# A change to a kernel

A Trainium2 kernel in raw Bass. Each change is traced through the code before it is run; then its result is given, and at the end why.

## The inputs

From the reference program:

~~~python
D_MODEL = 1024
BATCH = 1
SEQ = 512
DEPTH = 2
N_MIXERS = 2
HEAD_DIM = 64
N_HEADS = D_MODEL // HEAD_DIM
RWKV_DECAY_LORA = 64
RWKV_AAA_LORA = 64
RWKV_GATE_LORA = 128
RWKV_GN_EPS = 64e-5
MOBA_BLOCK = 256
MOBA_TOPK = 3
Q_CHUNK = 128
ROPE_THETA = 10000.0
MEM_TOKENS = 256
MEM_HEADS = 4
MEM_HEAD_DIM = D_MODEL // MEM_HEADS
MOE_GROUPS = 4
MOE_EXPERTS_PER_GROUP = 8
MOE_EXPERTS = MOE_GROUPS * MOE_EXPERTS_PER_GROUP
MOE_TOPK = 2
MOE_FF = D_MODEL // 2
MOE_ROW_BLOCK = 128
RMS_EPS = 1e-6
NEG_INF = -1e30
N_RWKV_LAYERS = (DEPTH + N_MIXERS - 1) // N_MIXERS
N_MOBA_LAYERS = DEPTH // N_MIXERS
kernel_name = "hybrid_rwkv7_moba_memxattn_hmoe"
F32 = jnp.float32
_drawn_inputs = setup_inputs
def setup_inputs(seed: int = 0) -> dict:
    key = jax.random.key(seed)
    ks = iter(jax.random.split(key, 40))
    D = D_MODEL
    def nrm(shape, scale):
        return jax.random.normal(next(ks), shape, F32) * scale
    def gain(shape):
        return 1.0 + nrm(shape, 0.05)
    NR, NM = N_RWKV_LAYERS, N_MOBA_LAYERS
    return {
        "x": nrm((BATCH, SEQ, D), 1.0),
        "mem": nrm((BATCH, MEM_TOKENS, D), 1.0),
        "positions": jnp.tile(jnp.arange(SEQ, dtype=jnp.int32)[None, :], (BATCH, 1)),
        "ln_mix": gain((DEPTH, D)),
        "ln_mem": gain((DEPTH, D)),
        "ln_memkv": gain((DEPTH, D)),
        "ln_ffn": gain((DEPTH, D)),
        "rw_mu": jax.random.uniform(next(ks), (NR, 6, D), F32),
        "rw_w0": nrm((NR, D), 0.5),
        "rw_w1": nrm((NR, D, RWKV_DECAY_LORA), D ** -0.5),
        "rw_w2": nrm((NR, RWKV_DECAY_LORA, D), 0.1 * RWKV_DECAY_LORA ** -0.5),
        "rw_a0": nrm((NR, D), 0.3),
        "rw_a1": nrm((NR, D, RWKV_AAA_LORA), D ** -0.5),
        "rw_a2": nrm((NR, RWKV_AAA_LORA, D), 0.1 * RWKV_AAA_LORA ** -0.5),
        "rw_g1": nrm((NR, D, RWKV_GATE_LORA), D ** -0.5),
        "rw_g2": nrm((NR, RWKV_GATE_LORA, D), RWKV_GATE_LORA ** -0.5),
        "rw_kk": 0.85 + nrm((NR, D), 0.05),
        "rw_ka": 1.0 + nrm((NR, D), 0.05),
        "rw_rk": nrm((NR, N_HEADS, HEAD_DIM), 0.3),
        "rw_wrkv": nrm((NR, 3, D, D), D ** -0.5),
        "rw_lnx_g": gain((NR, D)),
        "rw_lnx_b": nrm((NR, D), 0.01),
        "rw_wo": nrm((NR, D, D), D ** -0.5),
        "mb_wqkv": nrm((NM, D, 3 * D), D ** -0.5),
        "mb_wo": nrm((NM, D, D), D ** -0.5),
        "mx_wq": nrm((DEPTH, D, D), D ** -0.5),
        "mx_wkv": nrm((DEPTH, D, 2 * D), D ** -0.5),
        "mx_wo": nrm((DEPTH, D, D), D ** -0.5),
        "moe_wg": nrm((DEPTH, D, MOE_GROUPS), D ** -0.5),
        "moe_bg": nrm((DEPTH, MOE_GROUPS), 0.01),
        "moe_we": nrm((DEPTH, D, MOE_EXPERTS), D ** -0.5),
        "moe_be": nrm((DEPTH, MOE_EXPERTS), 0.01),
        "moe_w1": nrm((DEPTH, MOE_EXPERTS, D, MOE_FF), D ** -0.5),
        "moe_w3": nrm((DEPTH, MOE_EXPERTS, D, MOE_FF), D ** -0.5),
        "moe_w2": nrm((DEPTH, MOE_EXPERTS, MOE_FF, D), MOE_FF ** -0.5),
        "ln_f": gain((D,)),
    }
def setup_inputs(seed=0):
    import zlib
    import numpy as np
    out = dict(_drawn_inputs(seed))
    spreads = {}
    factors = {'ln_mem': 2.837, 'rw_w1': 3.755, 'rw_lnx_b': 2.853, 'moe_bg': 2.751, 'moe_be': 2.787}
    for name, (base, spread) in spreads.items():
        noise = np.random.default_rng([zlib.crc32(name.encode()), seed]).standard_normal(out[name].shape)
        drawn = base * np.exp(spread * noise) if base else spread * noise
        out[name] = __import__('jax').numpy.asarray(drawn.astype(out[name].dtype))
    for name, factor in factors.items():
        out[name] = (out[name] * factor).astype(out[name].dtype)
    return out
~~~

## The kernel

This version passes the check below. Parts that the changes do not touch are left out, as marked.

~~~python
import math
import concourse.bass as bass
import numpy as np
from concourse import mybir
from contextlib import ExitStack, nullcontext
F32 = mybir.dt.float32
F32R = mybir.dt.float32r
I32 = mybir.dt.int32
ALU = mybir.AluOpType
ACT = mybir.ActivationFunctionType
AX = mybir.AxisListType.X
P = 128
T, C, M = 512, 1024, 256
KT, TT, MT = C // P, T // P, M // P
# ... lines 15 to 18 left out
HB = 512
XH, XD = 4, 256
# ... lines 21 to 33 left out
PI_BELOW = 3.1415925
LN = ["ln_mix0", "ln_mix1", "ln_mem0", "ln_mem1", "ln_kv0", "ln_kv1"]
# ... lines 36 to 43 stand in the diff
    o = [("params",)]
    norm = lambda n: [("norm", n, k) for k in range(KT)]
    both = lambda s: [(s, half, t) for half in range(2) for t in range(TT)]
    per = lambda s, *a: [(s, *a, k) for k in range(KT)]
    seven = lambda *s: [(*s, m, i) for m in PRODUCTS for i in range(2)]
    o += norm(0) + [("sel",)] + seven("r") + seven("k")
# ... lines 50 to 56 left out
    o += [("gn_t", p, half) for p in range(PAIRS) for half in range(2)] + seven("rwkv_out")
    n = 1
    for l in range(2):
        if l == 1:
            o += mix_order() + [("mq", 1, t) for t in range(TT)] + seven("mk") + seven("mv") + per("mqT") + per("mkT")
            n += 1
            o += moba_order() + seven("moba_out")
        if l == 1:
            o += [("memT", l, i) for i in range(KT // 2)] + per("xk", l)
        o += [("xv", l, half, m) for half in range(2) for m in range(MT)] + norm(n) + seven("xq", l)
        n += 1
        o += [("xs", l, 0, i) for i in range(2)]
        for h in range(XH):
            if h + 1 < XH:
                o += [("xs", l, h + 1, i) for i in range(2)]
            o += ([("xo", l, h - 1, c) for c in range(2)] if h else []) + [("xp", l, h, m) for m in range(MT)]
        o += [("xo", l, XH - 1, c) for c in range(2)]
        o += attn_router_order(l) + [("rank", l), ("table", l)]
# ... lines 75 to 85 stand in the diff
def moba_order():
    scores = lambda p, q: [("ms", 2 * p + h, q) for h in range(2)] if p < PAIRS else []
    turned = lambda p, q: [("mp", 2 * p + h, q) for h in range(2)]
# ... lines 89 to 91 left out
    for p in range(PAIRS):
        for q in range(TT):
            o += scores(p + 1, q) + turned(p, q) + (spread(p - 1) if q == 0 else []) + (values(p - 1) if q == 1 else [])
    return o + spread(PAIRS - 1) + values(PAIRS - 1)
def chunk_steps():
# ... lines 97 to 99 left out
    pe += of(0, "gram_b", "gram_k", "turned", "y0")
    act += of(0, "decay", "growth") + of(1, "decay", "growth") + of(0, "bt", "kt", "y0")
    dve += of(0, *prep, "x0", "t0", "bn", "n", "k") + of(1, *prep)
    for c in range(CH):
        ahead = lambda *steps: of(c + 1, *steps)
        pe += of(c, "x1", "y1") + ahead("gram_b") + of(c, "x2", "y2", "t2") + ahead("gram_k")
        pe += of(c, "x3", "y3", "t3") + ahead("turned") + of(c, "x4", "y4", "t4") + ahead("y0")
# ... lines 107 to 112 left out
def trunk(nc, x_in, mem, positions, ln_mix, ln_mem, ln_memkv, ln_ffn, rw_mu, rw_w0, rw_w1, rw_w2, rw_a0, rw_a1,
# ... lines 114 to 116 left out
    with ctx:
# ... lines 118 to 124 left out
        big = sb("big", [P, 12 * C * 4])
# ... lines 126 to 131 left out
        HT = tiles(region(3), KT)
        keep = region(8)[:, 0:T]
        W = [tiles(region(4 + i), KT) for i in range(2)]
        R = [region(6 + i) for i in range(6)]
        RE = region(2)
        ident = sb("ident", [P, P])
        ones = sb("ones", [P, P])
        before = sb("before", [P, P])
# ... lines 140 to 179 left out
        lw1 = RE[:, 0:512].rearrange("p (k n) -> p k n", k=KT)
        la1 = RE[:, 512:1024].rearrange("p (k n) -> p k n", k=KT)
        lg1 = RE[:, 1024:2048].rearrange("p (k n) -> p k n", k=KT)
        lwa2 = RE[:, 2048:3072]
        lg2 = RE[:, 3072:4096]
        prow, qrow = W[0][:, 0, 0:P], W[0][:, 1, 0:P]
        filled = sem("filled")
# ... lines 187 to 192 left out
        squares_done, var_ready, std_ready, xn_ready = (sem(n) for n in
                                                        ("squares_done", "var_ready", "std_ready", "xn_ready"))
# ... lines 195 to 212 left out
        router_loaded, rows_stored, rows_cleared = (sem(n) for n in ("router_loaded", "rows_stored", "rows_cleared"))
# ... lines 214 to 225 left out
        gathers_ended, router_scaled = sem("gathers_ended"), sem("router_scaled")
        counts_in, gates_exp = sem("counts_in"), sem("gates_exp")
# ... lines 228 to 235 stand in the diff
            g = WHERE[name]
            eng.wait_ge(emptied[g % 8], g // 8 + 1)
# ... lines 238 to 276 left out
        kxTs = [r[:, 0:2048].rearrange("p (k m) -> p k m", k=KT) for r in (RE, R[1])]
# ... lines 278 to 281 left out
        oxT = tiles(R[3], KT)
# ... lines 283 to 287 left out
        pmT = [r.rearrange("p (h j q) -> p h j q", h=2, j=TT) for r in (RE, R[0])]
        ebs = [R[1][:, i * T:(i + 1) * T] for i in range(2)]
        rot = RE.rearrange("p (b s n) -> p b s n", b=4, s=2)
# ... lines 291 to 293 left out
        y = [RE[:, 2048 + b * HB:2048 + (b + 1) * HB] for b in range(2)]
# ... lines 295 to 297 left out
        wr = RE[:, 0:KT * 36].rearrange("p (k n) -> p k n", k=KT)
        br = RE[:, 288:324]
        at = [KT * 36 + 36]
        def tmp(*shape):
            size = int(np.prod(shape))
            r = RE[:, at[0]:at[0] + size]
# ... lines 304 to 307 left out
            return r.rearrange(f"p ({' '.join(names)}) -> p {' '.join(names)}", **dict(zip(names, shape)))
# ... lines 309 to 317 left out
        idx_rows, idx_y = (RE[:, 4096 - (i + 1) * NBP:4096 - i * NBP].bitcast(I32) for i in range(2))
# ... lines 319 to 322 left out
        def halves(w, last):
            for half in range(2):
                loads.append((w[:, half * HB:(half + 1) * HB].rearrange("(k p) n -> p k n", p=P), last(half)))
            PAIR.append(last(0)[:-1 if last(0)[0] in ("r", "k", "xk", "xq") else -2])
# ... lines 327 to 331 left out
        halves(rw_wo[0], tok_last("rwkv_out"))
        for l in range(2):
            if l == 1:
                for i, s in enumerate(("mq", "mk", "mv")):
                    halves(mb_wqkv[0, :, i * C:(i + 1) * C], tok_last(s))
                halves(mb_wo[0], tok_last("moba_out"))
# ... lines 338 to 340 left out
            halves(mx_wq[l], chan_last("xq", l))
            halves(mx_wo[l], tok_last("xattn_out", l))
        USE = {}
        for j, (_, last) in enumerate(loads):
            USE.setdefault(last[:-1] if last[0] in ("r", "k", "xk", "xq") else last[:-1], []).append(j)
# ... lines 346 to 352 stand in the diff
            return USE[stage + (half,)][0]
        def unstacks(eng, copy, p, half):
# ... lines 355 to 357 left out
            for hh in range(2):
                dst = HT[hh * L:(hh + 1) * L, p, half * 256:(half + 1) * 256].rearrange("p (c t) -> p c t", c=4)
# ... lines 360 to 383 left out
        def _(sp):
# ... lines 385 to 390 left out
            def load_pair(j):
                last = PAIR[j // 2 - 1] if j else None
                if last in SEVEN:
                    n = SEVEN.index(last)
                    sp.wait_ge(weight_sums, 4 * n + 4)
                    load(j, 0)
                    wait_filled(sp, last + (7, 1))
                    load(j + 1, 0)
                    wait_filled(sp, last + (5, 1))
                    load(j, 1)
                    wait_filled(sp, last + (3, 1))
# ... lines 402 to 475 left out
            for l in range(2):
# ... lines 477 to 487 left out
                else:
                    wait_filled(sp, ("xs", 0, XH - 1, 1))
# ... lines 490 to 493 left out
                wait_filled(sp, ("xo", l, XH - 1, 1))
# ... lines 495 to 509 stand in the diff
                sp.wait_ge(down_done[l], count)
                for b in range(2):
# ... lines 512 to 523 left out
        def _(pool):
# ... lines 525 to 575 left out
                pool.tensor_tensor(g_c, g_c, lnx[0], ALU.mult).then_inc(gates_done, 1)
            for i in range(GS):
# ... lines 578 to 584 stand in the diff
                pool.wait_ge(rows_cleared, 2 * (l + 1))
                pool.wait_ge(idx_ready, l + 1)
# ... lines 587 to 622 left out
        def _(act):
            A = nc.scalar.activation
# ... lines 625 to 629 left out
            def wait_x(norm, t):
                if norm == 0:
                    act.wait_ge(x_loaded, 16)
# ... lines 633 to 639 stand in the diff
                    wait_emptied(act, ("moba_out", 3, t % 2))
                else:
                    act.wait_ge(x_updated, 8 + 2 * t + 2)
            def norm_squares(norm):
                for t in range(TT):
                    wait_x(norm, t)
                    A(XN[:, t], x[:, t], ACT.Square, accum_out=ss[:, t:t + 1]).then_inc(squares_done, 1)
                act.wait_ge(var_ready, norm_turn(norm))
                A(rstd[:], ss[:], ACT.Sqrt).then_inc(std_ready, 1)
            def tile_std(norm, t):
                wait_x(norm, t)
                A(XN[:, t], x[:, t], ACT.Square, accum_out=ss[:, t:t + 1]).then_inc(squares_done, 1)
                act.wait_ge(var_ready, norm_turn(norm, t))
                A(rstd[:, t:t + 1], ss[:, t:t + 1], ACT.Sqrt).then_inc(std_ready, 1)
            def norm_out(norm, gain):
                for k in range(0, KT, 2):
                    name = ("norm", norm, k)
                    wait_filled(act, name)
                    empties(A(HT[:, k], bank(name)[:], ACT.Copy, scale=col(gain, k)), name)
# ... lines 659 to 668 left out
            def first_channels(stage, dst):
                for i in range(2):
                    name = stage + (1, i)
# ... lines 672 to 682 left out
            for p in range(KT):
                for stage, dst, c in (("decay", lam_all, 0), ("rate", ak_all, KT)):
                    wait_filled(act, (stage, p))
                    empties(A(tiles(dst, KT)[:, p], bank((stage, p))[:], ACT.Tanh, scale=0.5,
                              bias=half_w0a0[:, c + p:c + p + 1]), (stage, p))
            def stack(dst, name, half, t):
# ... lines 689 to 691 left out
                for even in range(2):
                    for hh in range(2):
                        last = A(d[hh * 64:hh * 64 + 64, 4 * half:4 * half + 4, 2 * t + even, :],
                                 src[even * 64:even * 64 + 64, :, hh, :], ACT.Copy)
                empties(last, name)
# ... lines 697 to 740 left out
            def turned_out(g, c):
                b = groups[g]
                wait_pe(act, g, c, "turned")
# ... lines 744 to 801 left out
            for l in range(2):
                if l == 1:
# ... lines 804 to 807 left out
                    for t in range(TT):
# ... lines 809 to 811 left out
                        for k in range(4):
                            ins = A(HT[:, 4 + k, t * P:(t + 1) * P], bank(name)[:, k * P:(k + 1) * P], ACT.Copy,
                                    scale=col("ln_mix1", 4 + k))
                        empties(ins, name)
                    for s, dst in (("mk", km), ("mv", vm)):
# ... lines 817 to 862 left out
                first_channels(("xq", l), qxT)
# ... lines 864 to 874 left out
                def xout(h):
                    name = ("xo", l, h, 0)
                    wait_filled(act, name)
                    empties(A(oxT[:, 2 * h], bank(name)[:], ACT.Copy), name)
                xexps(0)
                for h in range(XH):
                    if h + 1 < XH:
                        xexps(h + 1)
                    if h:
                        xout(h - 1)
                    name = ("xp", l, h, 0)
# ... lines 886 to 894 stand in the diff
                                  ACT.Copy), name)
                act.wait_ge(picks_ready, l + 1)
# ... lines 897 to 923 left out
        def _(dve):
# ... lines 925 to 930 left out
            def norm_scale(norm):
                dve.wait_ge(squares_done, 4 * norm + 4)
                V.tensor_scalar(ss[:], ss[:], 1.0 / C, RMS_EPS, ALU.mult, ALU.add).then_inc(var_ready, 1)
                dve.wait_ge(std_ready, norm_turn(norm))
                link(V.reciprocal(rstd[:], rstd[:]))
                for t in range(TT):
                    dst, src = XN[:, t], x[:, t]
                    if norm in NORM_FFN:
                        dst = dst.rearrange("p (k q) -> p k q", k=KT)
                        src = src.rearrange("p (q k) -> p k q", k=KT)
# ... lines 941 to 947 stand in the diff
            def norm_out(norm, gain):
                for k in range(1, KT, 2):
                    name = ("norm", norm, k)
                    wait_filled(dve, name)
                    empties(V.tensor_scalar(HT[:, k], bank(name)[:], col(gain, k), None, ALU.mult), name)
            def add_out(name, half, t):
                wait_filled(dve, name)
                d = x[:, t, half * HB:(half + 1) * HB]
                empties(V.tensor_tensor(d, bank(name)[:], d, ALU.add), name)
            def side_first(stage, a):
                a11, a12, a21, a22 = (a[:, 4 * h:4 * h + 4, i * 256:(i + 1) * 256] for i in range(2) for h in range(2))
                u = SUMS[stage]
                s1, s2, s3, s4 = side_of(stage)
                V.tensor_tensor(s3, a11, a21, ALU.subtract).then_inc(side_sums, 1)
                dve.wait_ge(side_sums, 4 * u + 1)
                V.tensor_tensor(s2, a22, s3, ALU.subtract).then_inc(side_sums, 1)
                dve.wait_ge(side_sums, 4 * u + 2)
            def side_last(stage, a):
                s1, s2, s3, s4 = side_of(stage)
                V.tensor_tensor(s4, a[:, 4:8, 0:256], s2, ALU.subtract).then_inc(side_sums, 1)
                V.tensor_tensor(s1, s2, a[:, 0:4, 0:256], ALU.add).then_inc(side_sums, 1)
            def t3(s):
                count = 16 * (PAIR.index(s) + 1)
# ... lines 971 to 973 left out
            def t2(s):
                n, count = SEVEN.index(s), 16 * (PAIR.index(s) + 1)
# ... lines 976 to 979 left out
            def t4(s):
                n, count = SEVEN.index(s), 16 * (PAIR.index(s) + 1)
# ... lines 982 to 985 left out
            def t1(s):
                n = SEVEN.index(s)
# ... lines 988 to 990 left out
            lo, hi = slice(0, HB), slice(HB, C)
            def ready(s, m, i):
# ... lines 993 to 1013 stand in the diff
                for i in range(2):
                    add(4, i, (2 + i, lo))
                for i in range(2):
# ... lines 1017 to 1022 stand in the diff
                cell = lambda r, c, i: dst[:, 4 * c + 2 * i:4 * c + 2 * i + 2, r * 256:(r + 1) * 256]
                def add(m, i, *parts):
                    ready(s, m, i)
                    for to, other in parts:
                        ins = V.tensor_tensor(cell(*to, i), bank(s + (m, i))[:].rearrange("p (j q) -> p j q", j=2),
                                              cell(*other, i), ALU.add)
                    empties(ins, s + (m, i))
                def pause(m):
                    if between and m in between:
                        between[m]()
                side_first(s, a)
                t3(s)
                t2(s)
                side_last(s, a)
# ... lines 1037 to 1054 left out
            def to_rows(s, dst, rotate):
                def add(m, i, *parts):
                    ready(s, m, i)
                    for (t, cols), (t_in, cols_in) in parts:
                        ins = V.tensor_tensor(dst[:, t, cols], bank(s + (m, i))[:], dst[:, t_in, cols_in], ALU.add)
                    empties(ins, s + (m, i))
# ... lines 1061 to 1066 left out
                for i in range(2):
                    wait_emptied(dve, s + (2, i))
                    add(6, i, ((i, hi), (2 + i, lo)))
                    rotate(i, 0)
                t1(s)
                for i in range(2):
                    add(4, i, ((2 + i, lo), (i, hi)))
                for i in range(2):
                    add(7, i, ((2 + i, hi), (i, hi)), same(2 + i, lo))
                for i in range(2):
                    wait_emptied(dve, s + (7, i))
                    rotate(2 + i, 0)
                    add(5, i, same(2 + i, hi), same(i, hi))
# ... lines 1080 to 1082 left out
                for i in range(2):
                    add(3, i, same(i, hi))
# ... lines 1085 to 1096 left out
            wait_filled(dve, ("norm", 0, KT - 1))
            for k in range(0, KT, 2):
                wait_emptied(dve, ("norm", 0, k))
                wait_emptied(dve, ("norm", 0, k + 1))
            dx = tiles(region(1), KT)
            V.tensor_scalar(dx[:, :, 0:1], HT[:, :, 0:1], -1.0, None, ALU.mult)
# ... lines 1103 to 1166 left out
            for even in range(2):
                for hh in range(2):
                    last = V.tensor_copy(d[hh * 64:hh * 64 + 64, :, :, even], src[even * 64:even * 64 + 64, :, :, hh])
# ... lines 1170 to 1186 left out
            def prepare(g, c):
# ... lines 1188 to 1195 left out
                if c:
                    wait_pe(dve, g, c - 1, "turned")
# ... lines 1198 to 1272 left out
                    if (2 * p + half) % 2 == 1:
                        unstacks(dve, V.tensor_copy, p, half)
# ... lines 1275 to 1281 stand in the diff
                    u = [0]
                    def turn(dst, t, half, at):
# ... lines 1284 to 1299 left out
                    for half in range(2):
# ... lines 1301 to 1308 left out
                        if half == 0:
# ... lines 1310 to 1312 left out
                            side_first(("mk",), HT)
                            side_last(("mk",), HT)
                    to_rows(("mk",), km, turn_key)
                    to_rows(("mv",), vm, lambda t, half: None)
# ... lines 1317 to 1327 left out
                    def weighted(p):
# ... lines 1329 to 1331 left out
                        empties(V.tensor_tensor(HT[:, p], bank(name)[:], ebs[p % 2], ALU.mult), name)
# ... lines 1333 to 1351 left out
                                if p:
                                    weighted(p - 1)
# ... lines 1354 to 1360 stand in the diff
                        name = ("memT", l, i)
                        wait_filled(dve, name)
# ... lines 1363 to 1374 left out
                wait_filled(dve, ("norm", NORM_MEM[l], KT - 1))
                for k in range(KT):
                    wait_emptied(dve, ("norm", NORM_MEM[l], k))
                to_channel_tiles(("xq", l), HT, qxT)
# ... lines 1379 to 1387 left out
                def xout(h):
                    name = ("xo", l, h, 1)
                    wait_filled(dve, name)
                    empties(V.tensor_copy(oxT[:, 2 * h + 1], bank(name)[:]), name)
                xmaxes(0)
                for h in range(XH):
                    if h + 1 < XH:
# ... lines 1395 to 1406 left out
                xout(XH - 1)
# ... lines 1408 to 1410 left out
                def tile_rows(t):
                    tile_rstd(NORM_FFN[l], t)
                    V.tensor_scalar(XN[:, t].rearrange("p (k q) -> p k q", k=KT), x[:, t].rearrange("p (q k) -> p k q", k=KT),
                                    rstd[:, t:t + 1], None, ALU.mult).then_inc(xn_ready, 1)
                def tile_turned(t):
                    name = ("fn", l, t, 0)
                    wait_filled(dve, name)
                    empties(V.tensor_copy(HT[:, 0:4, t * P:(t + 1) * P], bank(name)[:].rearrange("p (k q) -> p k q", k=4)), name)
                def tile_logits(t):
# ... lines 1420 to 1445 stand in the diff
                    link(V.tensor_tensor(tmp_, values, bc(best, [P, TT, width], 2), ALU.is_lt))
                    link(V.scalar_tensor_tensor(tmp_, tmp_, 1000.0, bc(iota[:, 0:width], [P, TT, width], 1), ALU.mult,
                                                ALU.add))
                    link(V.tensor_reduce(dst, tmp_, AX, ALU.min))
                dve.wait_ge(consts, 2)
# ... lines 1451 to 1457 stand in the diff
                link(V.tensor_reduce(gmax, gl, AX, ALU.max))
                first_of(gidx, gl, gmax, G, t4_)
# ... lines 1460 to 1571 left out
                def mix_turned(t):
# ... lines 1573 to 1575 left out
                    empties(V.tensor_tensor(HT[:, 0:4, t * P:(t + 1) * P], bank(name)[:].rearrange("p (k q) -> p k q", k=4),
# ... lines 1577 to 1584 left out
                for t in range(TT):
                    if t + 1 < TT:
                        combine(t + 1)
                    if l == 0:
                        tile_rstd(3, t)
                        V.tensor_scalar(XN[:, t], x[:, t], rstd[:, t:t + 1], None, ALU.mult).then_inc(xn_ready, 1)
# ... lines 1591 to 1594 left out
        def _(pe):
            nxt = [0]
            mm = nc.tensor.matmul
            def start(name):
                assert ORDER[nxt[0]] == name, (ORDER[nxt[0]], name)
                g = nxt[0]
                nxt[0] += 1
                if g >= 8:
                    pe.wait_ge(emptied[g % 8], g // 8)
                return ps[g % 8]
            def finish(ins):
                ins.then_inc(filled, 1)
            def weights(stage, half):
                j = load_index(stage, half)
                for h in range(2):
                    pe.wait_ge(w_loaded[j % 2][h], 16 * (j // 2 + 1))
                return W[j % 2]
            def transpose_norm(norm):
                for k in range(KT):
                    d = start(("norm", norm, k))
                    for t in range(TT):
                        if k == 0:
                            pe.wait_ge(xn_ready, 4 * norm + t + 1)
                        ins = nc.tensor.transpose(d[:, t * P:(t + 1) * P], XN[:, t, k * P:(k + 1) * P], ident[:])
                    finish(ins)
            def ht_ready(norm, k):
                wait_emptied(pe, ("norm", norm, k))
            def to_channels(stage, rhs, ready, n=T):
                for j in range(KT):
                    w = weights(stage, j // 4) if j % 4 == 0 else w
                    d = start(stage + (j,))
                    for k in range(KT):
                        if j == 0:
                            ready(k)
                        ins = mm(d[:, 0:n], lhsT=w[:, k, (j % 4) * P:(j % 4 + 1) * P], rhs=rhs[:, k, 0:n],
                                 start=k == 0, stop=k == KT - 1)
                    finish(ins)
            def to_tokens(stage, lhs, ready, nt=TT):
                for half in range(2):
                    w = weights(stage, half)
                    for t in range(nt):
                        d = start(stage + (half, t))
                        for k in range(KT):
                            if half == 0 and t == 0:
                                ready(k)
# ... lines 1640 to 1646 stand in the diff
                quarter = lambda r: r.rearrange("p (k n) -> p k n", k=4)
                def product(m, i, acts, w):
                    d = start(s + (m, i))
                    if s[0] in BY_CHANNEL:
                        for j in range(2):
                            at = slice((2 * i + j) * P, (2 * i + j + 1) * P)
                            for k in range(4):
                                ins = mm(d[:, j * 256:(j + 1) * 256], lhsT=quarter(w)[:, k, at], rhs=acts[:, k],
                                         start=k == 0, stop=k == 3)
                    else:
                        for k in range(4):
                            ins = mm(d[:], lhsT=acts[:, k, i * P:(i + 1) * P], rhs=quarter(w)[:, k], start=k == 0,
                                     stop=k == 3)
                    finish(ins)
                pe.wait_ge(w_loaded[0][0], count)
                for k in range(4):
                    ready(k)
                for i in range(2):
                    product(1, i, part(0, 0), b11)
                pe.wait_ge(w_loaded[0][1], count)
                for k in range(4, KT):
                    ready(k)
                for i in range(2):
                    product(2, i, part(0, 1), b21)
                pe.wait_ge(weight_sums, 4 * n + 2)
                pe.wait_ge(side_sums, 4 * u + 2)
                for i in range(2):
                    product(6, i, summed(2), b11)
                pe.wait_ge(weight_sums, 4 * n + 3)
                for i in range(2):
                    product(4, i, part(1, 1), b21)
                for i in range(2):
                    product(7, i, summed(3), b12)
                pe.wait_ge(weight_sums, 4 * n + 4)
                pe.wait_ge(side_sums, 4 * u + 4)
                for i in range(2):
# ... lines 1683 to 1688 stand in the diff
            nc.tensor.transpose(d[:, 0:48], prow[0:48, :], ident[0:48, 0:48])
            finish(nc.tensor.transpose(d[:, 48:136], qrow[0:88, :], ident[0:88, 0:88]))
# ... lines 1691 to 1695 left out
            finish(ins)
            mix_ready = lambda s: (lambda k: pe.wait_ge(mixed, s * KT + k + 1))
            xs = [tiles(R[i], KT) for i in range(3)]
            in_seven(("r",), xs[0], mix_ready(0))
            in_seven(("k",), xs[2], mix_ready(1))
            d = start(("hidden_wa",))
            pe.wait_ge(lora_loaded, 16 * 6)
            for k in range(KT):
                mix_ready(2)(k)
                mix_ready(3)(k)
                mm(d[0:64, :], lhsT=lw1[:, k], rhs=tiles(R[3], KT)[:, k], start=k == 0, stop=k == KT - 1)
                ins = mm(d[64:128, :], lhsT=la1[:, k], rhs=tiles(R[4], KT)[:, k], start=k == 0, stop=k == KT - 1)
            finish(ins)
            d = start(("hidden_g",))
            for k in range(KT):
                mix_ready(4)(k)
                ins = mm(d[:], lhsT=lg1[:, k], rhs=tiles(R[5], KT)[:, k], start=k == 0, stop=k == KT - 1)
            finish(ins)
            wait_emptied(pe, ("hidden_wa",))
            for p in range(KT):
                banks = start(("decay", p)), start(("rate", p))
                for h in range(2):
                    r = slice(h * 64, (h + 1) * 64)
                    finish(mm(banks[h][:], lhsT=lwa2[r, p * P:(p + 1) * P], rhs=hid_wa[r, :], start=True, stop=True))
            pe.wait_ge(hid_g_ready, 1)
            for half in range(2):
                for t in range(TT):
                    finish(mm(start(("gate", half, t))[:], lhsT=hid_g[:, t * P:(t + 1) * P],
                              rhs=lg2[:, half * HB:(half + 1) * HB], start=True, stop=True))
            def v_tile(half, t):
                w = weights(("v",), half)
                d = start(("v", half, t))
                for k in range(KT):
                    mix_ready(5)(k)
                    ins = mm(d[:], lhsT=tiles(RE, KT)[:, k, t * P:(t + 1) * P], rhs=w[:, k, :], start=k == 0,
                             stop=k == KT - 1)
                finish(ins)
# ... lines 1733 to 1737 left out
            for v in range(2):
                for g in range(4):
                    ins = mm(d[32 * g:32 * g + 32, :], lhsT=pick[:, v, 0], rhs=tiles(region(1), KT)[:, 2 * g + v], start=v == 0,
                             stop=v == 1)
            finish(ins)
# ... lines 1743 to 1745 left out
            for t, scaled in enumerate(KSCALES):
                if t:
                    v_tile(1, t)
                for p in scaled:
                    finish(mm(start(("kscale", p))[:], lhsT=spread_sel[p // 2 * 32:p // 2 * 32 + 32, p % 2, :],
                              rhs=krT[p // 2 * 32:p // 2 * 32 + 32, :], start=True, stop=True))
            d = start(("bonus",))
            for t in range(TT):
                for p in range(KT):
                    pe.wait_ge(prod_ready, p + 1)
                    c0 = (t * KT + p) * 2
                    ins = mm(d[:, c0:c0 + 2], lhsT=tiles(region(1), KT)[:, p, t * P:(t + 1) * P], rhs=pair_sel[:],
                             start=True, stop=True)
            finish(ins)
# ... lines 1760 to 1785 left out
            def turned(g, c):
                b = groups[g]
                wait_dve(pe, g, c, "k")
                each_head(ps[4 * g][:, 0:GP * L], L, (b["beta"], turn))
                each_head(ps[4 * g][:, GP * L:2 * GP * L], L, (b["kappa"], turn)).then_inc(pe_done[g], 1)
# ... lines 1791 to 1876 left out
            for l in range(2):
                if l == 1:
                    def mix_turned(t, banks):
                        pe.wait_ge(xn_ready, 4 * 3 + t + 1)
# ... lines 1881 to 1905 left out
                    for stage, src in (("mqT", qm), ("mkT", km)):
                        for p in range(KT):
                            d = start((stage, p))
                            for t in range(TT):
                                pe.wait_ge(rotated, (p // 4) * TT + t + 1 if stage == "mqT" else 4 * TT)
# ... lines 1911 to 1931 left out
                    def values(p):
# ... lines 1933 to 1936 left out
                        for j in range(TT):
                            for hh in range(2):
                                h = 2 * p + hh
                                ins = mm(d[hh * L:(hh + 1) * L, j * P:], lhsT=vm[:, j, h * L:(h + 1) * L],
                                         rhs=pmT[p % 2][:, hh, j, j * P:], start=j == 0, stop=j == TT - 1)
                        finish(ins)
                    def spread(p):
                        d = start(("eb", p))
                        pe.wait_ge(msum_inv, p + 1)
                        for t in range(TT):
                            for hh in range(2):
                                c0 = hh * TT + t
                                ins = mm(d[hh * L:(hh + 1) * L, t * P:(t + 1) * P],
                                         lhsT=einv[:, p % 2, c0:c0 + 1].to_broadcast([P, L]), rhs=ident[:], start=True, stop=True)
                        finish(ins)
                    for i in range(2):
                        for m in (2, 7, 5, 3):
                            wait_emptied(pe, ("mv", m, i))
# ... lines 1955 to 1967 left out
                    in_seven(("moba_out",), HT, lambda k: wait_emptied(pe, ("mo", k)))
# ... lines 1969 to 1973 left out
                in_seven(("xq", l), HT, lambda k: ht_ready(NORM_MEM[l], k))
                def xscores(h):
                    for i in range(2):
                        d = start(("xs", l, h, i))
                        if i == 0:
                            for m in ((2, 7) if h < 2 else (3, 5)):
                                for ii in range(2):
                                    wait_emptied(pe, ("xq", l, m, ii))
                            for c in (2 * h, 2 * h + 1):
                                wait_emptied(pe, ("xk", l, c))
                        for s in range(2):
                            q = 2 * i + s
                            for c in range(2):
                                ins = mm(d[:, s * M:(s + 1) * M], lhsT=qxT[:, 2 * h + c, q * P:(q + 1) * P],
                                         rhs=kxTs[l][:, 2 * h + c, :], start=c == 0, stop=c == 1)
                        finish(ins)
                def xvalues(h):
                    for c in range(2):
                        d = start(("xo", l, h, c))
                        for m in range(MT):
# ... lines 1994 to 1997 left out
                            ins = mm(d[:], lhsT=vx[:, m, h * XD + c * P:h * XD + (c + 1) * P], rhs=pxT[:, h % 2, m],
                                     start=m == 0, stop=m == MT - 1)
                        finish(ins)
                xscores(0)
                for h in range(XH):
                    if h + 1 < XH:
# ... lines 2004 to 2006 left out
                    for m in range(MT):
                        d = start(("xp", l, h, m))
                        for q in range(TT):
                            pe.wait_ge(xprob_ready, 16 * l + 4 * h + q + 1)
                            ins = nc.tensor.transpose(d[:, q * P:(q + 1) * P], px[:, h % 2, q, m * P:(m + 1) * P],
# ... lines 2012 to 2026 stand in the diff
                            c0 = (4 * half + k) * P
                            ins = nc.tensor.transpose(d[:, k * P:(k + 1) * P], XN[:, t, c0:c0 + P], ident[:])
                        finish(ins)
                def route(t):
                    d = start(("route", l, t))
                    pe.wait_ge(router_scaled, l + 1)
                    for half in range(2):
                        wait_emptied(pe, ("fn", l, t, half))
                    for k in range(KT):
# ... lines 2036 to 2057 stand in the diff
                for j in range(TT + 1):
                    ins = mm(d[:, 0:(TT + 1) * E], lhsT=before[:] if j == 0 else ones[:],
                             rhs=cnts[:, (TT - j) * E:(2 * TT + 1 - j) * E], start=j == 0, stop=j == TT)
                finish(ins)
                for _ in range(8):
                    mm(ps[7][:, 0:256], lhsT=zero[:, 0:P], rhs=zero[:], start=True, stop=True)
                pe.wait_ge(dest_ready, l + 1)
                d = start(("table", l))
                for i in range(2 * TT):
                    for half in range(2):
                        ins = mm(d[half * BR:(half + 1) * BR, 0:NBP], lhsT=row1h[:, i], rhs=blk1h[:, i], start=i == 0,
                                 stop=i == 2 * TT - 1)
                finish(ins)
# ... lines 2071 to 2075 left out
                def up(b, set_, number, turn, ks):
# ... lines 2077 to 2081 left out
                    for k in ks:
                        for half in range(2):
                            ins = mm(ps[2 + b][half * BR:(half + 1) * BR, :], lhsT=hgT[b][:, k],
# ... lines 2085 to 2093 left out
                def down(b, set_, number, turn, hg_turn):
# ... lines 2095 to 2097 left out
                    for f in range(FT):
# ... lines 2099 to 2101 left out
                        for half in range(2):
                            ins = mm(ps[5 + b][half * BR:(half + 1) * BR, :], lhsT=hT[b][:, c0:c0 + BR],
                                     rhs=w2[set_][:, f, half * HB:(half + 1) * HB], start=f == 0, stop=f == FT - 1)
                    ins.then_inc(down_done[l], 1)
                def keep_clock(n):
                    for _ in range(n):
                        mm(ps[7][:, 0:256], lhsT=zero[:, 0:P], rhs=zero[:], start=True, stop=True)
# ... lines 2109 to 2155 left out
~~~

## The check

Each version is built for the chip and then run in the instruction-level simulator with its race detector on. The run must end, and the outputs must be finite and agree with the reference within bounds. A version can fail by a data race, a semaphore race, a deadlock, NaN or inf, wrong values, a read of memory that it has not written, or a refusal by the build. The simulator fills memory that was never written with NaN and refuses most reads of bytes that still belong to an earlier tile. The race detector takes semaphore waits and drains, with what follows from them, as order. Queue order serves between TensorE's matmuls and transposes, except in the row-tile case below; on another engine it does not order a compute instruction's write after an earlier compute instruction's read, whatever the distance. It also counts as data races, when nothing orders them, two engines on one PSUM bank and 32-partition quadrant, reads included; two matmuls from different row tiles of one tiling mode into one bank and quadrant; and two Pool instructions in which different Q7 cores both read or both write the same 16 partitions, the cores being counted from each operand's start partition. A wait on an engine's compute instruction covers its earlier compute instructions. Most reads of SBUF or PSUM bytes last written under another tensor's name are refused, padding included.

## Change 1, to the kernel above

~~~diff
--- before.py
+++ after.py
@@ -36,8 +36,10 @@
 RW = ["mu0", "mu1", "mu2", "mu3", "mu4", "mu5", "w0", "a0", "kk", "ka", "rk"]
 COL = {n: i * KT for i, n in enumerate(LN + RW)}
 PRODUCTS = (1, 2, 6, 4, 7, 5, 3)
-SEVEN = [("r",), ("k",), ("rwkv_out",), ("xq", 0), ("mk",), ("mv",), ("moba_out",), ("xq", 1)]
-SUMS = dict(zip(SEVEN, (0, 1, 2, 3, 4, 4, 5, 6)))
+SEVEN = [("r",), ("k",), ("rwkv_out",), ("xq", 0), ("xattn_out", 0), ("mk",), ("mv",), ("moba_out",), ("xq", 1),
+         ("xattn_out", 1)]
+SUMS = dict(zip(SEVEN, (0, 1, 2, 3, 4, 5, 5, 6, 7, 8)))
+FFN_ORDER = (2, 3, 0, 1)
 BY_CHANNEL = ("r", "k", "xq")
 KSCALES = (range(0, 3), range(3, 6), range(6, 8), range(0))
 def bank_group_order():
@@ -75,11 +77,11 @@
         n += 1
     return o
 def attn_router_order(l):
-    out = lambda half, t: [("xattn_out", l, half, t)]
+    product = lambda m, *i: [("xattn_out", l, m, j) for j in i or (0, 1)]
     turned = lambda t: [("fn", l, t, half) for half in range(2)]
     route = lambda t: [("route", l, t)]
-    return (out(0, 0) + out(1, 0) + out(0, 1) + out(1, 1) + turned(0) + out(0, 2) + out(1, 2) + route(0) + turned(1)
-            + out(0, 3) + turned(2) + route(1) + out(1, 3) + route(2) + turned(3) + route(3))
+    return ([name for m in PRODUCTS[:-1] for name in product(m)] + product(3, 0) + turned(2) + product(3, 1) + turned(3)
+            + route(2) + turned(0) + route(3) + turned(1) + route(0) + route(1))
 def mix_order():
     turned = lambda t: [("mn", t, half) for half in range(2)]
     return turned(0) + [name for t in range(TT) for name in (turned(t + 1) if t + 1 < TT else []) + [("mq", 0, t)]]
@@ -228,8 +230,10 @@
         lnf_loaded, out_ready, out_stored = sem("lnf_loaded"), sem("out_ready"), sem("out_stored")
         NORM_MEM, NORM_FFN = [1, 4], [2, 5]
         TILED = [2, 3, 5, 6]
+        def place(norm, t):
+            return FFN_ORDER.index(t) if norm in NORM_FFN else t
         def norm_turn(norm, t=0):
-            return sum(TT if m in TILED else 1 for m in range(norm)) + t + 1
+            return sum(TT if m in TILED else 1 for m in range(norm)) + place(norm, t) + 1
         def wait_filled(eng, name):
             eng.wait_ge(filled, WHERE[name] + 1)
         def wait_emptied(eng, name):
@@ -346,7 +350,9 @@
         b11, b21, b12, b22 = (region(4 + i)[:, h * 2048:(h + 1) * 2048] for i in range(2) for h in range(2))
         sides = [[r[:, i * 1024:(i + 1) * 1024].rearrange("p (k q) -> p k q", k=4) for i in range(4)]
                  for r in (R[5], region(1))]
-        side_of = lambda stage: sides[0] if stage in (("r",), ("k",)) else sides[1]
+        in_place = [oxT[:, 0:4, 0:256], RE[:, 3072:4096].rearrange("p (k q) -> p k q", k=4), oxT[:, 0:4, 256:512],
+                    oxT[:, 4:8, 0:256]]
+        side_of = lambda stage: {"r": sides[0], "k": sides[0], "xattn_out": in_place}.get(stage[0], sides[1])
         def load_index(stage, half):
             if stage[0] in ("r", "k", "xk", "xq"):
                 return USE[stage][half]
@@ -495,15 +501,15 @@
                 up_matrices(l, 0, 0)
                 down_matrix(l, 0, 0)
                 up_matrices(l, 1, 1)
-                wait_filled(sp, ("xattn_out", l, 1, TT - 1))
+                wait_filled(sp, ("xattn_out", l, 3, 1))
                 down_matrix(l, 1, 1)
-                for t in range(TT):
-                    sp.wait_ge(xn_ready, 4 * NORM_FFN[l] + t + 1)
+                for t in FFN_ORDER:
+                    sp.wait_ge(xn_ready, 4 * NORM_FFN[l] + place(NORM_FFN[l], t) + 1)
                     for k in range(2):
                         sp.dma_start(h_rows[l].rearrange("(t p k) c -> t k p c", p=P, k=2)[t, k], XN[:, t]
                                      ).then_inc(rows_stored, 16)
                 up_matrices(l, 2, 2)
-                wait_filled(sp, ("fn", l, TT - 1, 1))
+                wait_filled(sp, ("fn", l, FFN_ORDER[-1], 1))
                 sp.wait_ge(rows_stored, 128 * (l + 1))
                 down_matrix(l, 2, 2)
                 count = experts(l)
@@ -578,7 +584,7 @@
                 pool.wait_ge(gn_scaled, i + 1)
                 pool.tensor_tensor(sliced(r_all, i), sliced(r_all, i), sliced(ak_all, i), ALU.add).then_inc(gn_done, 1)
             for l in range(2):
-                wait_filled(pool, ("route", l, TT - 1))
+                wait_filled(pool, ("route", l, FFN_ORDER[-1]))
                 for b in range(2):
                     pool.tensor_copy(hg[b].rearrange("p (a c) -> p a c", c=256),
                                      zero[0:BR].unsqueeze(1).to_broadcast([BR, C // 256, 256])).then_inc(rows_cleared, 1)
@@ -633,7 +639,7 @@
                 elif norm == 1:
                     wait_emptied(act, ("rwkv_out", 3, t % 2))
                 elif norm in (2, 5):
-                    wait_emptied(act, ("xattn_out", norm // 3, 1, t))
+                    wait_emptied(act, ("xattn_out", norm // 3, 3 if t < 2 else 5, t % 2))
                 elif norm == 3:
                     act.wait_ge(x_updated, 2 * t + 2)
                 elif norm == 4:
@@ -886,9 +892,9 @@
                     wait_filled(act, name)
                     empties(A(pxT[:, h % 2, 0], bank(name)[:], ACT.Copy), name)
                 xout(XH - 1)
-                for t in range(TT):
+                for t in FFN_ORDER:
                     tile_std(NORM_FFN[l], t)
-                    for turned in ((), (0,), (1, 2), (3,))[t]:
+                    for turned in ((), (3, 0, 1), (), (2,))[t]:
                         name = ("fn", l, turned, 1)
                         wait_filled(act, name)
                         empties(A(HT[:, 4:8, turned * P:(turned + 1) * P], bank(name)[:].rearrange("p (k q) -> p k q", k=4),
@@ -941,7 +947,7 @@
                     V.tensor_scalar(dst, src, rstd[:, t:t + 1], None, ALU.mult).then_inc(xn_ready, 1)
             def tile_rstd(norm, t):
                 one = slice(t, t + 1)
-                dve.wait_ge(squares_done, 4 * norm + t + 1)
+                dve.wait_ge(squares_done, 4 * norm + place(norm, t) + 1)
                 V.tensor_scalar(ss[:, one], ss[:, one], 1.0 / C, RMS_EPS, ALU.mult, ALU.add).then_inc(var_ready, 1)
                 dve.wait_ge(std_ready, norm_turn(norm, t))
                 link(V.reciprocal(rstd[:, one], rstd[:, one]))
@@ -993,21 +999,21 @@
                 wait_filled(dve, s + (m, i))
                 if m != 1:
                     wait_emptied(dve, s + (PRODUCTS[PRODUCTS.index(m) - 1], i))
-            def to_residual(s):
+            def to_residual(s, a, ending=None):
                 def add(m, i, *parts):
                     ready(s, m, i)
                     for t, cols in parts:
                         ins = V.tensor_tensor(x[:, t, cols], bank(s + (m, i))[:], x[:, t, cols], ALU.add)
                     empties(ins, s + (m, i))
-                side_first(s, HT)
+                side_first(s, a)
                 t3(s)
                 for i in range(2):
                     add(1, i, (i, lo), (i, hi), (2 + i, lo), (2 + i, hi))
                 t2(s)
-                side_last(s, HT)
                 for i in range(2):
                     add(2, i, (i, lo))
                 t4(s)
+                side_last(s, a)
                 for i in range(2):
                     add(6, i, (i, hi), (2 + i, lo), (2 + i, hi))
                 t1(s)
@@ -1017,6 +1023,9 @@
                     add(7, i, (2 + i, lo), (2 + i, hi))
                 for i in range(2):
                     add(5, i, (2 + i, hi), (i, hi))
+                if ending:
+                    ending(lambda i: add(3, i, (i, hi)))
+                    return
                 for i in range(2):
                     add(3, i, (i, hi))
             def to_channel_tiles(s, a, dst, between=None):
@@ -1275,7 +1284,7 @@
             for p in range(PAIRS):
                 for half in range(2):
                     wait_emptied(dve, ("gn_t", p, half))
-            to_residual(("rwkv_out",))
+            to_residual(("rwkv_out",), HT)
             for l in range(2):
                 if l == 1:
                     dve.wait_ge(sines_ready, 1)
@@ -1354,7 +1363,7 @@
                     weighted(PAIRS - 1)
                     for p in range(PAIRS):
                         wait_emptied(dve, ("mo", p))
-                    to_residual(("moba_out",))
+                    to_residual(("moba_out",), HT)
                 if l == 1:
                     mem_scaled(1)
                     for i in range(KT // 2):
@@ -1420,26 +1429,24 @@
                     name = ("route", l, t)
                     wait_filled(dve, name)
                     empties(V.tensor_tensor(logits[:, t], bank(name)[:, 0:36], br, ALU.add), name)
-                out = lambda half, t: add_out(("xattn_out", l, half, t), half, t)
-                out(0, 0)
-                out(1, 0)
-                tile_rows(0)
-                out(0, 1)
-                out(1, 1)
-                tile_rows(1)
-                tile_turned(0)
-                out(0, 2)
-                out(1, 2)
-                tile_rows(2)
-                tile_turned(1)
-                tile_logits(0)
-                out(0, 3)
-                tile_turned(2)
-                tile_logits(1)
-                out(1, 3)
-                tile_rows(3)
-                tile_logits(2)
-                tile_turned(3)
+                def ending(last):
+                    tile_rows(2)
+                    last(0)
+                    tile_rows(3)
+                    tile_turned(2)
+                    tile_rows(0)
+                    last(1)
+                    tile_turned(3)
+                    tile_rows(1)
+                    tile_turned(0)
+                    tile_logits(2)
+                    tile_turned(1)
+                    tile_logits(3)
+                    tile_logits(0)
+                for h in range(XH):
+                    for c in range(2):
+                        wait_emptied(dve, ("xo", l, h, c))
+                to_residual(("xattn_out", l), oxT, ending)
                 def bc(a, shape, axis):
                     return a.unsqueeze(axis).to_broadcast(shape)
                 def first_of(dst, values, best, width, tmp_):
@@ -1451,7 +1458,7 @@
                 link(V.memset(one32, 1.0))
                 link(V.memset(cnts, 0.0))
                 link(V.tensor_scalar(step7, iota[:, 0:7], float(BR), float(BR), ALU.mult, ALU.add))
-                tile_logits(TT - 1)
+                tile_logits(FFN_ORDER[-1])
                 for t in range(TT):
                     wait_emptied(dve, ("route", l, t))
                 gl = logits[:, :, 0:G]
@@ -1640,7 +1647,7 @@
                             ins = mm(d[:], lhsT=lhs[:, k, t * P:(t + 1) * P], rhs=w[:, k, :], start=k == 0,
                                      stop=k == KT - 1)
                         finish(ins)
-            def in_seven(s, a, ready):
+            def in_seven(s, a, ready, between=None):
                 n, u, count = SEVEN.index(s), SUMS[s], 16 * (PAIR.index(s) + 1)
                 part = lambda i, h: a[:, 4 * h:4 * h + 4, 256 * i:256 * (i + 1)]
                 summed = lambda i: side_of(s)[i - 1]
@@ -1683,6 +1690,8 @@
                     product(5, i, summed(1), b21)
                 for i in range(2):
                     product(3, i, summed(4), b22)
+                    if i == 0 and between:
+                        between()
             pe.wait_ge(consts, 1)
             pe.wait_ge(params_loaded, 16 * 9)
             d = start(("params",))
@@ -2012,15 +2021,8 @@
                                                       ident[:])
                         finish(ins)
                 xvalues(XH - 1)
-                def out(half, t):
-                    w = weights(("xattn_out", l), half)
-                    d = start(("xattn_out", l, half, t))
-                    for k in range(KT):
-                        wait_emptied(pe, ("xo", l, k // 2, k % 2))
-                        ins = mm(d[:], lhsT=oxT[:, k, t * P:(t + 1) * P], rhs=w[:, k, :], start=k == 0, stop=k == KT - 1)
-                    finish(ins)
                 def turned(t):
-                    pe.wait_ge(xn_ready, 4 * NORM_FFN[l] + t + 1)
+                    pe.wait_ge(xn_ready, 4 * NORM_FFN[l] + place(NORM_FFN[l], t) + 1)
                     for half in range(2):
                         d = start(("fn", l, t, half))
                         for k in range(4):
@@ -2036,22 +2038,14 @@
                         ins = mm(d[:, 0:36], lhsT=HT[:, k, t * P:(t + 1) * P], rhs=wr[:, k, :], start=k == 0,
                                  stop=k == KT - 1)
                     finish(ins)
-                out(0, 0)
-                out(1, 0)
-                out(0, 1)
-                out(1, 1)
+                in_seven(("xattn_out", l), oxT, lambda k: wait_emptied(pe, ("xo", l, k // 2, k % 2)), lambda: turned(2))
+                turned(3)
+                route(2)
                 turned(0)
-                out(0, 2)
-                out(1, 2)
+                route(3)
+                turned(1)
                 route(0)
-                turned(1)
-                out(0, 3)
-                turned(2)
                 route(1)
-                out(1, 3)
-                route(2)
-                turned(3)
-                route(3)
                 pe.wait_ge(counts_in, l + 1)
                 pe.wait_ge(consts, 2)
                 d = start(("rank", l))
~~~

### Trace

1. Hunks in order.
- Constants: `SEVEN` gains `("xattn_out", l)`, `SUMS` becomes (0,1,2,3,4,5,5,6,7,8), and `FFN_ORDER = (2,3,0,1)` is new.
- `attn_router_order`: 14 products, 8 `fn`, 4 `route`, so 26 PSUM names a layer where there were 20.
- `place` and `norm_turn`: positions of `squares_done`, `var_ready`, `std_ready` and `xn_ready` for FFN norms.
- `in_place`, `side_of`: operand sums in `oxT` and in RE[3072:4096].
- SP, Pool and ACT waits are renamed; ACT's tile order changes.
- `to_residual`: takes `a` and `ending`, and `side_last` moves behind product 2 and `t4`.
- DVE and PE: the projection becomes `to_residual` and `in_seven`, with `turned(2)` between the two halves of product 3.

2. Do the in-place sums destroy operands still needed? `a11, a12, a21, a22` unpack with i outer, so a11=[0:4,0:256], a12=[4:8,0:256], a21=[0:4,256:512], a22=[4:8,256:512]. By `in_place`, s1 is a11, s3 is a21, s4 is a12, and s2 is in RE. `side_first` writes s3=a11−a21 over a21. PE reads a11 (product 1), a12 (2), s2 (6), a22 (4), s3 (7), s1 (5), s4 (3), and never plain a21. a22 stays intact.

3. s4 overwrites a12 and s1 overwrites a11. Are products 1 and 2 finished? `side_last` now follows `add(2, i, ...)`, whose `ready` does `wait_filled(dve, s + (m, i))` for i=0 and 1. `filled` is raised by the last matmul of (2,1), and the Trainium skill's TensorE page says matmuls complete in program order, so both reads are over. On DVE itself, the s3 instruction read a11 and is covered by `side_sums` ≥ 4u+1; s2 is covered by 4u+2 before `side_last`. s4 reads a12 elementwise at the address it writes, and s1 likewise on a11. `tensor_tensor` has no 2-port mode on the VectorE page, and all partitions start at 0. No hazard.

4. Is `oxT` complete when `side_first` runs? DVE loops `wait_emptied(dve, ("xo", l, h, c))` over all eight; ACT wrote c=0 and DVE c=1. During product 1 PE reads token columns 0:256 of channels 0:4 while DVE writes columns 256:512: disjoint bytes. Product 7 reads s3 after `side_sums` ≥ 4u+2.

5. RE[3072:4096] for s2: who else holds it? `kxTs[0]` is RE[0:2048], `wr` and `br` end at 324, `y` is RE[2048:3072]. Placement of `px`, `pxT` and `vx` is left out. If one lay there, its last reader is PE before `xo` was filled, and DVE has waited for every `xo`. `tmp`, `idx_rows` and `idx_y` are written by later steps; `tile_logits` follows product 3's fill, thus after product 6. Destinations of `up_matrices` and `down_matrix` are left out. `down_matrix(l, 1, 1)` waits for product (3,1), the last reader of W and `oxT`.

6. Counters. `SUMS` in execution order: r 0, k 1, rwkv 2, xq0 3, xattn0 4, mk/mv 5, moba 6, xq1 7, xattn1 8; `side_sums` rises four each. `weight_sums` uses n=0..9 in the same order. `PAIR` strips `tok_last("xattn_out", l)` by two items, which gives the `SEVEN` key if `tok_last` (left out) has the shape the indexing needs. A following `load_pair` waits for `last + (7,1)`, a name that now exists.

7. Does the moved `side_last` stall rwkv_out or moba_out? PE's product 6 needs only 4u+2, from `side_first`; 4u+4 is needed at product 5. DVE reaches `side_last` after products 1 and 2 and `t4`. `t4`'s body is partly left out, but it stood before `add(6)` already.

8. Row completion: tokens 2 and 3 get their last addition in product 5, tokens 0 and 1 in product 3. ACT's `3 if t < 2 else 5, t % 2` matches. Each `add` on x waits for the preceding product's `emptied`, ordering the read-modify-writes.

9. ORDER against PE by relative index: 1→0,1; 2→2,3; 6→4,5; 4→6,7; 7→8,9; 5→10,11; (3,0)→12; fn2→13,14; (3,1)→15; fn3→16,17; route2→18; fn0→19,20; route3→21; fn1→22,23; route0→24; route1→25. PE issues exactly this.

10. Run the handshake. After (5,1) DVE enters `tile_rows(2)`: it wants squares 4·norm+1, and ACT's first tile is 2, gated by (5,0). `xn_ready` reaches +1, and fn2 needs indices 5 and 6 emptied: done. `last(0)` then needs (3,0), already issued. `tile_rows(3)` meets ACT's second tile. ACT then empties fn(2,1), DVE fn(2,0). `tile_rows(0)` needs (3,0) emptied: done by `last(0)`. `last(1)` needs (3,1), which PE issues after fn2. fn3 uses banks of 8 and 9, free.

11. The end: `tile_rows(1)` needs (3,1) emptied, done, and ACT reaches it before its turned list (3,0,1). PE's route3 waits for fn3 on both engines; ACT empties it after `tile_std(1)`, which needs only DVE. fn1 uses the banks of 14 and 15, route1 that of 17; all are emptied. DVE logits run 2,3,0 and then `FFN_ORDER[-1]`=1, the order of fills. No cycle.

12. Six more names move later banks. PE writes `ps[7]` directly between `rank` and `table`; is `rank` ever in bank 7? Lines 50 to 56 are left out. A count from the PE stages (params, norm, sel, r, k, LoRA, gates, v, kscale, bonus, gn_t, rwkv_out, memory) puts rank near 200, bank 0, and 308 later, bank 4. The count depends on unseen names, so a small doubt remains. Earlier route banks are emptied before `counts_in`.

13. SP stores in `FFN_ORDER` with `place`, still eight DMAs, 128 in `rows_stored`. Pool waits for route 1 and SP for fn 1, each the last of its kind.

14. Nothing printed fails. The riskiest access is s1 and s4 written over live `oxT` blocks; `add(2, i, (i, lo))` before `side_last(s, a)` closes it. What remains are the bank position of `rank`, unseen waits, and slight rounding before the router's choice. The forecast is a pass.

Verdict before the run: it passes the check (chance of passing: 80 in 100).

### Result

The version passed the check. It also gave the right result on a Trainium2 chip.

## Why change 1 passed

A near version failed with a data race:

~~~text
RaceCondition: Single-core race (core 0)
WRITE(big) without proper synchronization with prior op WRITE(big) which is Activation instruction #415, but this WRITE is only synchronized with Activation instructions through #414.
Prior Instruction I-2565 : ACT Activation wait:S[filled]>=195 out=[dt.float32@big_set+14336:[[49152, 128], [512, 4], [1, 128]]] in=[dt.float32@ps2_set:[[512, 128], [1, 512]], 0, 1, 0] func=ActivationFunctionType.Copy  update:S[emptied2]++1
Current Instruction I-912 :  PL TensorCopy out=[dt.float32@big_set+15360:[[49152, 64], [1, 1024]]] in=[dt.float32@zero_set:[[256, 64], [0, 4], [1, 256]]]  update:S[rows_cleared]++1
~~~

From that version to this one:

~~~diff
--- before.py
+++ after.py
@@ -585,5 +585,5 @@
                 pool.tensor_tensor(sliced(r_all, i), sliced(r_all, i), sliced(ak_all, i), ALU.add).then_inc(gn_done, 1)
             for l in range(2):
-                wait_filled(pool, ("route", l, TT - 1))
+                wait_filled(pool, ("route", l, FFN_ORDER[-1]))
                 for b in range(2):
                     pool.tensor_copy(hg[b].rearrange("p (a c) -> p a c", c=256),
~~~

Reordering the tiles also reorders the routes, so a waiter on "the last route" must follow. PE now ends with `route(2)`, `turned(0)`, `route(3)`, `turned(1)`, `route(0)`, `route(1)`. Pool clears `hg`, which the message places over part of `HT`. This version waits with `wait_filled(pool, ("route", l, FFN_ORDER[-1]))`, that is route 1. Its matmuls follow `wait_emptied(pe, ("fn", l, t, half))` for tile 1, and ACT copies tiles 3, 0, 1 in that order, so every ACT write to `HT` is over. PE's last reads of `HT` end with the same fill.

The near version kept `("route", l, TT - 1)`, route 3. Up to it PE has waited only for the copies of tiles 2 and 3, and nothing there waits for those of tile 0. The message shows the gap: `HT` starts at 3 x 4096 = 12288, so 14336 is `HT[:, 4:8]` at token column 0, ACT's copy of ("fn", 0, 0, 1). Pool's 1024 elements from 15360 cover channels 6 and 7 of it. Pool is ordered through #414, likely tile 3's copy, but not #415. The deciding rule, as the check states it, is that a wait on an engine's compute instruction covers its earlier compute instructions, not later ones.

Before the change, route 3 was the last issued, and that protected the old line.

The trace in hindsight. The forecast was right. Step 13 holds the deciding line, "Pool waits for route 1", but treats it as a rename: it never sets `hg` against `HT` nor follows route 1's wait back to ACT's copies. Steps 2 to 4, on the in-place sums, are sound, and step 3's order of `add(2, ...)` before `side_last` is a second real risk, closed. Step 12 rested on unseen names; the message's 195 makes ("fn", 0, 0, 1) number 194 at relative place 20, so layer 0's names from `attn_router_order` start at 174 and `rank` is 200, bank 0, as counted. Step 5 (unseen placement of `px`, `pxT`, `vx`), step 6 (`tok_last`), step 7 (`t4`) and step 12's `counts_in` remark rested on left-out lines; the pass settles them for this check.

To carry over. When a change reorders tiles, find every wait that used the old last tile as a sign that a buffer is free, and check that the new last tile's fill follows all writes and reads of the bytes about to be reused.
